# A change to a kernel

A Trainium2 kernel in Tile for eight cores. Each change is traced through the code before it is run; then its result is given, and at the end why.

## The inputs

From the reference program:

~~~python
D_MODEL = 2048
BATCH = 1
SEQ = 256
DEPTH = 2
CHUNK = 64
N_A_LAYERS = DEPTH // 2
N_B_LAYERS = DEPTH - N_A_LAYERS
POOL_WINDOWS = (2, 4, 8, 16)
N_POOL_GROUPS = len(POOL_WINDOWS)
POOL_GROUP = D_MODEL // N_POOL_GROUPS
N_HEADS = 8
HEAD_DIM = D_MODEL // (2 * N_HEADS)
V_HEAD_DIM = 2 * HEAD_DIM
ROT_DIM = HEAD_DIM // 4
ROPE_THETA = 500000.0
D_FF = 4 * D_MODEL
Q_BLOCK = 128
EPS = 1e-6
kernel_name = "yoco_pool_diffattn_encoder"
_drawn_inputs = setup_float32
def setup_float32(seed: int = 0) -> dict:
    key = jax.random.key(0)
    ks = jax.random.split(key, 16)
    f32 = jnp.float32
    nrm = lambda k, shape: jax.random.normal(k, shape, f32)
    x = nrm(ks[0], (BATCH, SEQ, D_MODEL))
    mix_norm = 1.0 + 0.02 * nrm(ks[1], (DEPTH, D_MODEL))
    mlp_norm = 1.0 + 0.02 * nrm(ks[2], (DEPTH, D_MODEL))
    pool_w = nrm(ks[3], (N_A_LAYERS, N_POOL_GROUPS, POOL_GROUP, POOL_GROUP)) * POOL_GROUP ** -0.5
    pool_scale = 1.0 + 0.02 * nrm(ks[4], (N_A_LAYERS, D_MODEL))
    kv_norm = 1.0 + 0.02 * nrm(ks[5], (D_MODEL,))
    w_kv = nrm(ks[6], (D_MODEL, 2 * D_MODEL)) * D_MODEL ** -0.5
    w_q = nrm(ks[7], (N_B_LAYERS, D_MODEL, D_MODEL)) * D_MODEL ** -0.5
    lam = 0.1 * nrm(ks[8], (N_B_LAYERS, 4, HEAD_DIM))
    subln = 1.0 + 0.02 * nrm(ks[9], (N_B_LAYERS, V_HEAD_DIM))
    w_o = nrm(ks[10], (N_B_LAYERS, D_MODEL, D_MODEL)) * D_MODEL ** -0.5
    w_mlp_in = nrm(ks[11], (DEPTH, D_MODEL, D_FF)) * D_MODEL ** -0.5
    w_mlp_out = nrm(ks[12], (DEPTH, D_FF, D_MODEL)) * D_FF ** -0.5
    final_norm = 1.0 + 0.02 * nrm(ks[13], (D_MODEL,))
    return {"x": x, "mix_norm": mix_norm, "mlp_norm": mlp_norm, "pool_w": pool_w,
            "pool_scale": pool_scale, "kv_norm": kv_norm, "w_kv": w_kv, "w_q": w_q,
            "lam": lam, "subln": subln, "w_o": w_o, "w_mlp_in": w_mlp_in,
            "w_mlp_out": w_mlp_out, "final_norm": final_norm}
def setup_float32(seed=0):
    import zlib
    import numpy as np
    out = dict(_drawn_inputs(seed))
    spreads = {}
    factors = {'mix_norm': 3.575,
     'mlp_norm': 2.721,
     'pool_scale': 3.861,
     'kv_norm': 6.576,
     'subln': 7.792,
     'final_norm': 2.789}
    for name, (base, spread) in spreads.items():
        noise = np.random.default_rng([zlib.crc32(name.encode()), seed]).standard_normal(out[name].shape)
        drawn = base * np.exp(spread * noise) if base else spread * noise
        out[name] = __import__('jax').numpy.asarray(drawn.astype(out[name].dtype))
    for name, factor in factors.items():
        out[name] = (out[name] * factor).astype(out[name].dtype)
    return out
def setup_inputs():
    return {k: jnp.asarray(v).astype(jnp.bfloat16) for k, v in setup_float32(0).items()}
~~~

## The kernel

This version passes the check below.

~~~python
import math
import ml_dtypes
import numpy as np
import concourse.bass as bass
from concourse import mybir
BF = mybir.dt.bfloat16
F32 = mybir.dt.float32
ACT = mybir.ActivationFunctionType
ALU = mybir.AluOpType
AX = mybir.AxisListType
X = ("core_a", "core_b", "hbm")
GROUPS = [list(range(8))]
D, S, P, NK = 2048, 256, 128, 16
EPS = 1e-6
LAM_INIT = 0.8 - 0.6 * math.exp(-0.3)
SM = 128.0 ** -0.5
WINDOWS = (2, 4, 8, 16)
NEG = -1e30
DEPTH = 4
def input_shard_spec():
    return {
        "pool_w": (None, None, None, ("core_b", "hbm")),
        "w_q": (None, None, X),
        "w_mlp_in": (None, None, X),
        "w_mlp_out": (None, X, None),
    }
def _consts():
    pm = np.zeros((4, P, 272), np.float64)
    for g, w in enumerate(WINDOWS):
        m = np.zeros((S, S))
        for s in range(S):
            lo = max(0, s - w + 1)
            m[lo:s + 1, s] = 1.0 / min(s + 1, w)
            m[s, s] -= 1.0
        pm[g, :, :144] = m[:P, :144]
        pm[g, :, 144:] = m[P:, P:]
    cb = np.zeros((P, 4, P), np.float64)
    cb[:, 0] = np.eye(P)
    for p in range(P):
        cb[(p + 16) % 32 if p < 32 else p, 1, p] = 1.0
    cb[0, 2, :64] = 1.0
    cb[0, 3, 64:] = NEG
    pos = np.arange(S, dtype=np.float64)
    inv = 500000.0 ** (-np.arange(0, 32, 2, dtype=np.float64) / 32)
    ang = (pos[:, None].astype(np.float32) * inv[None, :].astype(np.float32)).astype(np.float64)
    cs = np.ones((P, 2, S))
    cs[:, 1] = 0.0
    cs[:16, 0] = np.cos(ang).T
    cs[16:32, 0] = np.cos(ang).T
    cs[:16, 1] = -np.sin(ang).T
    cs[16:32, 1] = np.sin(ang).T
    bf = ml_dtypes.bfloat16
    return pm.astype(np.float32).astype(bf), cb.astype(np.float32).astype(bf), cs.astype(np.float32)
def kernel(tc, ins, outs):
    nc = tc.nc
    out = outs[0]
    pm_np, cb_np, cs_np = _consts()
    pm_d = nc.inline_tensor(pm_np, name="poolmat")
    cb_d = nc.inline_tensor(cb_np, name="cbf")
    cs_d = nc.inline_tensor(cs_np, name="ropecs")
    E = mybir.EngineType
    with (
        tc.sbuf_pool(name="w", bufs=1) as wp,
        tc.sbuf_pool(name="a", bufs=1) as ap,
        tc.sbuf_pool(name="t", bufs=2) as tp,
        tc.psum_pool(name="acc", bufs=4) as pacc,
        tc.psum_pool(name="ps", bufs=4) as pps,
    ):
        bufA = [ap.tile([P, 8, 2, P], BF, name=f"bufA{c}") for c in range(2)]
        bufB = [ap.tile([P, 8, 2, P], BF, name=f"bufB{c}") for c in range(2)]
        bufC = [ap.tile([P, 8, 2, P], BF, name=f"bufC{c}") for c in range(2)]
        bufF = [ap.tile([P, 8, 130], F32, name=f"fin_{c}") for c in range(2)]
        st = [[ap.tile([P, P], F32, name=f"st{i}_{h}") for h in range(2)] for i in range(3)]
        all_rx = bufA + bufB + bufC + bufF + st[0] + st[1] + st[2]
        for row in st:
            for t in row:
                nc.vector.memset(t[:], 0.0)
        with tc.collective(replica_groups=GROUPS, shared_outs=[t[:] for t in all_rx], sems=20) as cc:
            with tc.manual_schedule(engines={E.PE, E.DVE, E.Activation, E.Pool, E.SP}):
                _body(tc, ins, out, (pm_d, cb_d, cs_d), (wp, ap, tp, pacc, pps), (bufA, bufB, bufC, bufF, st), cc)
def _weave(stream, inserts):
    for i, fn in enumerate(stream):
        for extra in inserts.get(i, ()):
            extra()
        fn()
def _body(tc, ins, out, consts, pools, bufs, cc):
    nc = tc.nc
    pm_d, cb_d, cs_d = consts
    wp, ap, tp, pacc, pps = pools
    bufA, bufB, bufC, bufF, st = bufs
    sem_pool = iter(cc.sems)
    loads = []
    def wload(dst, src):
        ins_ = nc.sync.dma_start(out=dst, in_=src)
        if len(loads) >= DEPTH:
            tc.add_manual_dep(
                ins_.ins, loads[-DEPTH].ins.name,
                mybir.DependencyInfo(mybir.DependencyClass.Sync, mybir.DependencyReason.DATA),
                reason="bounded load queue",
            )
        loads.append(ins_)
        return ins_
    def gather(dst_ap, src_ap, pat):
        s_ = next(sem_pool)
        inc = cc.remote_dma_broadcast_einops(dst_ap, src_ap, remote_sem=s_, repeat=pat)
        cc.wait_inc(s_, inc, acquire=[dst_ap])
    def scatter(dst_ap, src_ap, pat):
        s_ = next(sem_pool)
        inc = cc.remote_dma_broadcast_einops(dst_ap, src_ap, remote_sem=s_, rearrange=pat)
        cc.wait_inc(s_, inc, acquire=[dst_ap])
    def acc_tile():
        return pacc.tile([P, 512], F32, name="acc")
    def ps_tile():
        return pps.tile([P, 512], F32, name="ps")
    def psb_tile():
        return pps.tile([P, 1024], BF, name="ps")
    def evac(i, dst, src):
        if i % 2 == 0:
            nc.vector.tensor_copy(dst, src)
        else:
            nc.scalar.copy(dst, src)
    def bc(ap_, n):
        return ap_.unsqueeze(1).to_broadcast([ap_.shape[0], n, ap_.shape[1]])
    pid_s = nc.sync.partition_id()
    pid_v = nc.vector.partition_id()
    ca_s = nc.sync.snap(pid_s // 4)
    ca_v = nc.vector.snap(pid_v // 4)
    x = ap.tile([P, 2, D], BF, name="x")
    def load_x(t):
        for half in range(2):
            sl = slice(half * 1024, (half + 1) * 1024)
            nc.sync.dma_start(out=x[:, t, sl], in_=ins["x"][0, t * P:(t + 1) * P, sl])
    cb = ap.tile([P, 4, P], BF, name="cb")
    growA = ap.tile([P, P], BF, name="growA")
    growB = ap.tile([P, P], BF, name="growB")
    nc.vector.memset(growA[:], 0.0)
    nc.vector.memset(growB[:], 0.0)
    def rows(nm):
        src = ins[nm]
        flat = src[:, :].flatten() if len(src.shape) == 2 else src[:]
        return flat.rearrange("(r c) -> r c", c=P)
    load_x(0)
    nc.scalar.dma_start(out=cb[:], in_=cb_d[:])
    nc.scalar.dma_start(out=growA[0:32, :], in_=rows("mix_norm"))
    nc.scalar.dma_start(out=growA[64:80, :], in_=rows("pool_scale"))
    nc.scalar.dma_start(out=growA[32:64, :], in_=rows("mlp_norm"))
    nc.scalar.preload_act_table_set("natural_log_exp_and_others")
    pm = ap.tile([P, 2, 272], BF, name="pm")
    pw = ap.tile([P, 2, 4, P], BF, name="pw")
    for c in range(2):
        nc.sync.dma_start(out=pm[:, c, :], in_=pm_d[bass.ds(ca_s + 2 * c, 1), :, :].rearrange("g p f -> p (g f)"))
    for c in range(2):
        nc.sync.dma_start(
            out=pw[:, c, :, :],
            in_=ins["pool_w"][0, bass.ds(ca_s + 2 * c, 1), :, :].rearrange("g (k p) n -> p (g k) n", p=P),
        )
    load_x(1)
    w_in0 = [wp.tile([P, 1024], BF, name=f"wA{k}", tag=f"wA{k}") for k in range(16)]
    w_out0 = [[wp.tile([P, 1024], BF, name=f"wB{c}_{f}", tag=f"wB{c}_{f}") for f in range(8)] for c in range(2)]
    w_kv = [wp.tile([P, 4, 2, 256], BF, name=f"wkv{i}") for i in range(4)]
    w_q = [wp.tile([P, 4, 256], BF, name=f"wq{i}") for i in range(4)]
    w_o = [wp.tile([P, 4, 2, P], BF, name=f"wo{i}") for i in range(4)]
    def load_in(tiles, l, ks):
        for k in ks:
            wload(tiles[k][:], ins["w_mlp_in"][l, k * P:(k + 1) * P, :])
    def load_out(tiles, l):
        for c in range(2):
            for f in range(8):
                wload(tiles[c][f][:], ins["w_mlp_out"][l, f * P:(f + 1) * P, c * 1024:(c + 1) * 1024])
    cs = ap.tile([32, 2, S], F32, name="cs")
    lamt = ap.tile([P, 4, P], BF, name="lamt")
    fg = ap.tile([P, 2, P], BF, name="fg")
    load_in(w_in0, 0, range(16))
    nc.sync.dma_start(out=growB[0:16, :], in_=rows("kv_norm"))
    nc.sync.dma_start(out=growB[32:34, :], in_=rows("subln"))
    load_out(w_out0, 0)
    nc.sync.dma_start(out=cs[:], in_=cs_d[0:32, :, :])
    nc.sync.dma_start(out=lamt[:], in_=ins["lam"][0, :, :].partition_broadcast(P))
    kv_r = ins["w_kv"][:, :].rearrange("(k p) n -> p k n", p=P)
    q_r = ins["w_q"][0, :, :].rearrange("(k p) n -> p k n", p=P)
    o_r = ins["w_o"][0, :, :].rearrange("(k p) n -> p k n", p=P)
    for i in range(4):
        ks = slice(4 * i, 4 * i + 4)
        for j in range(2):
            wload(w_kv[i][:, :, j, :], kv_r[:, ks, bass.ds(pid_s * 256 + j * D, 256)])
        wload(w_q[i][:], q_r[:, ks, :])
    for i in range(4):
        ks = slice(4 * i, 4 * i + 4)
        for c in range(2):
            wload(w_o[i][:, :, c, :], o_r[:, ks, bass.ds(pid_s * P + c * 1024, P)])
    for c in range(2):
        nc.sync.dma_start(out=fg[:, c, :], in_=ins["final_norm"][bass.ds(pid_s * P + c * 1024, P)].partition_broadcast(P))
    ident, perm, mkl, mkr = (cb[:, i, :] for i in range(4))
    ones_b = ap.tile([P, P], BF, name="ones_b")
    nc.vector.memset(ones_b[:], 1.0)
    ones_f = ap.tile([P, P], F32, name="ones_f")
    nc.vector.memset(ones_f[:], 1.0)
    eps_t = ap.tile([P, 1], F32, name="eps_t")
    nc.vector.memset(eps_t[:], EPS)
    xg = ap.tile([P, 2, 2, 512], BF, name="xg", tag="part0")
    xo = ap.tile([P, 2, 2, P], BF, name="xo")
    pooled = ap.tile([P, 2, 8, P], BF, name="pooled", tag="part1")
    pr = ap.tile([P, 2, 272], BF, name="pr")
    ssq = ap.tile([P, 2, 4], F32, name="ssq")
    rx0 = ap.tile([P, 2], F32, name="rx0")
    hA = [ap.tile([P, 2, P], F32, name=f"hA{h}") for h in range(2)]
    hB = [ap.tile([P, 2, P], F32, name=f"hB{h}") for h in range(2)]
    hC = [ap.tile([P, 2, P], F32, name=f"hC{h}") for h in range(2)]
    send = [ap.tile([P, 2, P], BF, name=f"send{h}") for h in range(2)]
    osend = [ap.tile([P, 2, P], BF, name=f"osend{h}") for h in range(2)]
    stat_send = [ap.tile([1, P], F32, name=f"stat_send{h}") for h in range(2)]
    G = ap.tile([P, P], F32, name="G")
    GB = ap.tile([P, P], F32, name="GB")
    gown = ap.tile([P, 16], F32, name="gown")
    gmix = ap.tile([P, 2, 4], F32, name="gmix")
    def x_copies(t):
        nc.vector.tensor_copy(xg[:, t], x[:, t].rearrange("p (c a n) -> p c a n", c=2, a=2)[:, :, bass.ds(ca_v, 1), :].rearrange("p c a n -> p c (a n)"))
        nc.vector.tensor_copy(xo[:, t], x[:, t].rearrange("p (c s n) -> p c s n", c=2, s=8)[:, :, bass.ds(pid_v, 1), :].rearrange("p c s n -> p c (s n)"))
    def x_ssq(t, cut):
        junk = tp.tile([P, 1024], BF, name="junk", bufs=1)
        junk2 = tp.tile([P, 1024], BF, name="junk2", bufs=1)
        nc.scalar.activation(junk[:], x[:, t, 0:1024], ACT.Square, accum_out=ssq[:, t, 0:1])
        nc.scalar.activation(junk[:, 0:cut - 1024], x[:, t, 1024:cut], ACT.Square, accum_out=ssq[:, t, 1:2])
        nc.vector.scalar_tensor_tensor(junk2[:, 0:D - cut], x[:, t, cut:D], 1.0, x[:, t, cut:D], ALU.mult, ALU.mult,
                                       accum_out=ssq[:, t, 2:3])
    def x_r(t):
        nc.vector.tensor_reduce(rx0[:, t:t + 1], ssq[:, t, 0:3], AX.X, ALU.add)
        nc.scalar.activation(rx0[:, t:t + 1], rx0[:, t:t + 1], ACT.Ln, scale=1.0 / D, bias=eps_t[:])
        nc.scalar.activation(rx0[:, t:t + 1], rx0[:, t:t + 1], ACT.Exp, scale=-0.5)
        sl = slice(0, 144) if t == 0 else slice(144, 272)
        nc.vector.tensor_scalar(pr[:, :, sl], pm[:, :, sl], rx0[:, t:t + 1], None, ALU.mult)
    xps = [None, None]
    def x_transpose(t):
        xps[t] = psb_tile()
        for c in range(2):
            nc.tensor.transpose(xps[t][:, c * P:(c + 1) * P], xo[:, t, c, :], ident)
    def x_hcopy(t):
        nc.vector.tensor_copy(hA[t][:].rearrange("p c s -> p (c s)"), xps[t][:, 0:256])
    def gains():
        gp = psb_tile()
        nc.tensor.transpose(gp[:, :P], growA[:], ident)
        nc.vector.tensor_copy(G[:], gp[:, :P])
        nc.vector.tensor_copy(gown[:], G[:].rearrange("p (g s) -> p g s", s=8)[:, :, bass.ds(pid_v, 1)].rearrange("p g s -> p (g s)"))
        nc.vector.tensor_copy(gmix[:], G[:, 0:16].rearrange("p (c a k) -> p c a k", c=2, a=2)[:, :, bass.ds(ca_v, 1), :].rearrange("p c a k -> p c (a k)"))
        for c in range(2):
            for k in range(4):
                nc.gpsimd.tensor_scalar(pw[:, c, k, :], pw[:, c, k, :], gmix[:, c, k:k + 1], None, ALU.mult)
    def pool_mm(t):
        for c in range(2):
            a = acc_tile()
            for k in range(4):
                xk = slice(k * P, (k + 1) * P)
                if t == 0:
                    nc.tensor.matmul(a[:, xk], lhsT=xg[:, 0, c, xk], rhs=pr[:, c, 0:128], start=k == 0, stop=k == 3,
                                     skip_group_check=True)
                else:
                    nc.tensor.matmul(a[:, xk], lhsT=xg[:, 1, c, xk], rhs=pr[:, c, 144:272], start=k == 0, stop=False,
                                     skip_group_check=True)
                    nc.tensor.matmul(a[:, k * P:k * P + 16], lhsT=xg[:, 0, c, xk], rhs=pr[:, c, 128:144], start=False,
                                     stop=k == 3, skip_group_check=True)
            evac(c, pooled[:, t, 4 * c:4 * c + 4, :].rearrange("p k s -> p (k s)"), a[:])
    def pool_y(t):
        y = ps_tile()
        for c in range(2):
            for k in range(4):
                nc.tensor.matmul(y[:, c * P:(c + 1) * P], lhsT=pw[:, c, k, :], rhs=pooled[:, t, 4 * c + k, :],
                                 start=(c == 0 and k == 0), stop=(c == 1 and k == 3))
        for c in range(2):
            nc.vector.scalar_tensor_tensor(hA[t][:, c, :], y[:, c * P:(c + 1) * P], gown[:, 8 + c:9 + c], hA[t][:, c, :],
                                           ALU.mult, ALU.add)
            if c == 0:
                nc.scalar.activation(send[t][:, c, :], hA[t][:, c, :], ACT.Copy, scale=gown[:, 4 + c:5 + c])
            else:
                nc.vector.tensor_scalar(send[t][:, c, :], hA[t][:, c, :], gown[:, 4 + c:5 + c], None, ALU.mult)
        gather(bufA[t][:].rearrange("p r c s -> p r (c s)"), send[t][:].rearrange("p c s -> p (c s)"), "R p f -> S p R f")
    def stat_send_part(h, i, t):
        sq = tp.tile([P, 2, P], BF, name="sq")
        nc.scalar.activation(sq[:], h[:], ACT.Square)
        sp = ps_tile()
        for c in range(2):
            nc.tensor.matmul(sp[:, :P], lhsT=ones_b[:], rhs=sq[:, c, :], start=c == 0, stop=c == 1)
        nc.scalar.copy(stat_send[t][:], sp[0:1, :P])
        gather(st[i][t][0:8, :], stat_send[t][:], "R p f -> S (R p) f")
    def stat_bcast(i, t, scale):
        sp = ps_tile()
        nc.tensor.matmul(sp[:, :P], lhsT=ones_f[:], rhs=st[i][t][:], start=True, stop=True)
        r = ap.tile([P, P], F32, name=f"rb{t}")
        nc.scalar.activation(r[:], sp[:, :P], ACT.Ln, scale=1.0 / D, bias=eps_t[:])
        nc.scalar.activation(r[:], r[:], ACT.Exp, scale=scale)
        return r
    def stat_natural(i, t, scale):
        sp = ps_tile()
        nc.tensor.matmul(sp[:, 0:1], lhsT=st[i][t][:], rhs=ones_f[:, 0:1], start=True, stop=True)
        r = ap.tile([P, 1], F32, name=f"rn{i}_{t}")
        nc.scalar.activation(r[:], sp[:, 0:1], ACT.Ln, scale=1.0 / D, bias=eps_t[:])
        nc.scalar.activation(r[:], r[:], ACT.Exp, scale=scale)
        return r
    def mlp_in_streams(w, hin, u):
        banks = []
        def mm(b, j, k):
            f = 4 * b + j
            nc.tensor.matmul(banks[b][:, j * P:(j + 1) * P], lhsT=w[k][:, f * P:(f + 1) * P], rhs=hin[:, k % 8, k // 8, :],
                             start=(j == 0 and k == 0), stop=(j == 3 and k == 15))
        def relu2(b):
            r = tp.tile([P, 512], BF, name="relu")
            nc.scalar.activation(r[:], banks[b][:], ACT.Relu)
            nc.vector.tensor_tensor(u[:, 4 * b:4 * b + 4, :].rearrange("p f s -> p (f s)"), r[:], r[:], ALU.mult)
        first = [lambda: banks.extend([acc_tile(), acc_tile()])]
        for k in range(8):
            for b in range(2):
                for j in range(4):
                    first.append(lambda b=b, j=j, k=k: mm(b, j, k))
        second = []
        for b in range(2):
            for k in range(8, 16):
                for j in range(4):
                    second.append(lambda b=b, j=j, k=k: mm(b, j, k))
            second.append(lambda b=b: relu2(b))
        return first, second
    def mlp_out0_stream(u, part, t):
        out_ = []
        box = [None]
        for q in range(4):
            c, s0 = q // 2, 4 * (q % 2)
            def new():
                box[0] = ps_tile()
            out_.append(new)
            for j in range(4):
                for f in range(8):
                    def mm(j=j, f=f, c=c, s0=s0):
                        nc.tensor.matmul(box[0][:, j * P:(j + 1) * P], lhsT=w_out0[c][f][:, (s0 + j) * P:(s0 + j + 1) * P],
                                         rhs=u[:, f, :], start=(j == 0 and f == 0), stop=(j == 3 and f == 7))
                    out_.append(mm)
            out_.append(lambda q=q, c=c, s0=s0: evac(q, part[:, s0:s0 + 4, c, :], box[0][:].rearrange("p (s n) -> p s n", n=P)))
        out_.append(lambda: scatter(bufB[t][:].rearrange("p r c s -> p r (c s)"), part[:].rearrange("p s c n -> p s (c n)"),
                                    "R p S f -> S p R f"))
        return out_
    rr = {}
    def sum0(t):
        z = ps_tile()
        for r in range(8):
            nc.tensor.matmul(z[:, :S], lhsT=ident, rhs=bufB[t][:, r].rearrange("p c s -> p (c s)"), start=r == 0, stop=r == 7)
        tmp = tp.tile([P, 2, P], F32, name="tmp")
        nc.vector.tensor_tensor(tmp[:], z[:, :S].rearrange("p (c s) -> p c s", c=2), bc(rr["m0", t][:], 2), ALU.mult)
        nc.vector.tensor_tensor(send[t][:], tmp[:], hA[t][:], ALU.add)
        gather(bufC[t][:].rearrange("p r c s -> p r (c s)"), send[t][:].rearrange("p c s -> p (c s)"), "R p f -> S p R f")
        nc.vector.tensor_tensor(hB[t][:], tmp[:], hA[t][:], ALU.add)
    x_copies(0)
    x_ssq(0, 1408)
    x_transpose(0)
    gains()
    x_r(0)
    x_hcopy(0)
    pool_mm(0)
    x_copies(1)
    pool_y(0)
    x_ssq(1, 1792)
    x_transpose(1)
    x_r(1)
    x_hcopy(1)
    pool_mm(1)
    stat_send_part(hA[0], 0, 0)
    pool_y(1)
    stat_send_part(hA[1], 0, 1)
    u0 = [ap.tile([P, 8, P], BF, name=f"u0_{t}", tag=f"u{t}") for t in range(2)]
    inA, inB = (mlp_in_streams(w_in0, bufA[t], u0[t]) for t in range(2))
    def gains2():
        gp = psb_tile()
        nc.tensor.transpose(gp[:, :P], growB[:], ident)
        nc.vector.tensor_copy(GB[:], gp[:, :P])
        nc.vector.tensor_scalar(gq[:], G[:, 16:32], SM, None, ALU.mult)
        nc.vector.tensor_scalar(gsub[:], GB[:, 32:34], 1.0 - LAM_INIT, None, ALU.mult)
    gq = ap.tile([P, 16], F32, name="gq")
    gsub = ap.tile([P, 2], F32, name="gsub")
    lprod = ap.tile([P, 2, P], F32, name="lprod")
    lred = ap.tile([P, 2], F32, name="lred")
    lamf = ap.tile([P, 1], F32, name="lamf")
    def lam():
        nc.vector.tensor_tensor(lprod[:], lamt[:, 0::2, :], lamt[:, 1::2, :], ALU.mult)
        nc.vector.tensor_reduce(lred[:], lprod[:], AX.X, ALU.add)
        nc.scalar.activation(lred[:], lred[:], ACT.Exp)
        nc.vector.tensor_tensor(lamf[:], lred[:, 0:1], lred[:, 1:2], ALU.subtract)
        nc.vector.tensor_scalar(lamf[:], lamf[:], LAM_INIT, None, ALU.add)
    def scale_w(i):
        for j in range(4):
            k = 4 * i + j
            wv = w_kv[i][:, j, :, :].rearrange("p a n -> p (a n)")
            nc.vector.tensor_scalar(wv, wv, GB[:, k:k + 1], None, ALU.mult)
            nc.vector.tensor_scalar(w_q[i][:, j, :], w_q[i][:, j, :], gq[:, k:k + 1], None, ALU.mult)
    def rr_set(nm, i, t, scale):
        rr[nm, t] = stat_bcast(i, t, scale)
    _weave(inA[0], {})
    _weave(inB[0], {})
    _weave(inA[1], {8: [lambda: rr_set("m0", 0, 0, -1.0)], 16: [lambda: rr_set("m0", 0, 1, -1.0)]})
    _weave(inB[1], {40: [gains2]})
    w_in1 = [wp.tile([P, 1024], BF, name=f"wA{k}x", tag=f"wA{k}") for k in range(16)]
    load_in(w_in1, 1, range(16))
    part = [ap.tile([P, 8, 2, P], BF, name=f"part{t}", tag=f"part{t}") for t in range(2)]
    _weave(mlp_out0_stream(u0[0], part[0], 0), {60: [lam]})
    _weave(mlp_out0_stream(u0[1], part[1], 1),
           {35: [lambda: scale_w(0)], 50: [lambda: sum0(0)], 75: [lambda: stat_send_part(send[0], 1, 0), lambda: scale_w(1)],
            105: [lambda: scale_w(2)]})
    w_out1 = [[wp.tile([P, 1024], BF, name=f"wB{c}_{f}x", tag=f"wB{c}_{f}") for f in range(8)] for c in range(2)]
    load_out(w_out1, 1)
    raw = [ap.tile([P, 4, P], BF, name=f"raw{t}") for t in range(2)]
    vs = ap.tile([P, 2, S], BF, name="vs")
    qk = [None, None]
    vb = [None, None]
    def qkv_stream(t):
        def mm(g, k):
            w = w_q[k // 4][:, k % 4, g * P:(g + 1) * P] if g < 2 else w_kv[k // 4][:, k % 4, 0, (g - 2) * P:(g - 1) * P]
            nc.tensor.matmul(qk[t][:, g * P:(g + 1) * P], lhsT=w, rhs=bufC[t][:, k % 8, k // 8, :],
                             start=(g == 0 and k == 0), stop=(g == 3 and k == 15))
        def vmm(k):
            nc.tensor.matmul(vb[t][:, :S], lhsT=bufC[t][:, k % 8, k // 8, :], rhs=w_kv[k // 4][:, k % 4, 1, :],
                             start=k == 0, stop=k == 15)
        def new():
            qk[t] = acc_tile()
            vb[t] = acc_tile()
        s_ = [new]
        for k in range(16):
            for g in range(4):
                s_.append(lambda g=g, k=k: mm(g, k))
        for k in range(16):
            s_.append(lambda k=k: vmm(k))
        return s_
    def rope_a(t):
        nc.vector.tensor_tensor(raw[t][:], qk[t][:].rearrange("p (g s) -> p g s", g=4), bc(rr["kv", t][:], 4), ALU.mult)
        t1 = tp.tile([32, 4, P], F32, name="t1", tag="junk", bufs=1)
        nc.gpsimd.tensor_tensor(t1[:], raw[t][0:32], bc(cs[:, 0, t * P:(t + 1) * P], 4), ALU.mult)
        rr["t1", t] = t1
    def rope_b(t):
        rot = ps_tile()
        nc.tensor.matmul(rot[:], lhsT=perm, rhs=raw[t][:].rearrange("p c s -> p (c s)"), start=True, stop=True)
        t2 = tp.tile([32, 4, P], F32, name="t2", tag="junk2", bufs=1)
        nc.vector.tensor_tensor(t2[:], rot[0:32, :].rearrange("p (g s) -> p g s", g=4), bc(cs[:, 1, t * P:(t + 1) * P], 4), ALU.mult)
        nc.vector.tensor_tensor(raw[t][0:32], rr["t1", t][:], t2[:], ALU.add)
    def v_evac(t):
        nc.scalar.activation(vs[:, t, :], vb[t][:, :S], ACT.Copy, scale=rr["kvn", t][:, 0:1])
    at = [ap.tile([P, (t + 1) * P], BF, name=f"at{t}") for t in range(2)]
    aT = [ap.tile([P, t + 1, P], BF, name=f"aT{t}") for t in range(2)]
    ob = [None, None]
    def scores(t):
        nk = (t + 1) * P
        sc = ps_tile()
        scv = sc[:].rearrange("p (c n) -> p c n", c=2)[:, :, 0:nk]
        for c in range(2):
            for kt in range(t + 1):
                nc.tensor.matmul(scv[:, c, kt * P:(kt + 1) * P], lhsT=raw[t][:, c, :], rhs=raw[kt][:, 2 + c, :],
                                 start=(c == 0 and kt == 0), stop=False, skip_group_check=True)
            nc.tensor.matmul(scv[:, c, nk - P:nk], lhsT=mkl, rhs=mkr, start=False, stop=c == 1, skip_group_check=True)
        mx = tp.tile([P, 2], F32, name="mx")
        nc.vector.tensor_reduce(mx[:], scv, AX.X, ALU.max, negate=True)
        ex = tp.tile([P, 2, S], F32, name="ex")
        zs = tp.tile([P, 2], F32, name="zs")
        for c in (1, 0):
            nc.scalar.activation(ex[:, c, 0:nk], scv[:, c, :], ACT.Exp, bias=mx[:, c:c + 1], accum_out=zs[:, c:c + 1])
        iz = tp.tile([P, 2], F32, name="iz")
        e1 = tp.tile([P, S], F32, name="e1")
        nc.vector.reciprocal(iz[:, 1:2], zs[:, 1:2])
        nc.vector.tensor_scalar(e1[:, 0:nk], ex[:, 1, 0:nk], iz[:, 1:2], lamf[:], ALU.mult, ALU.mult)
        nc.vector.reciprocal(iz[:, 0:1], zs[:, 0:1])
        nc.vector.scalar_tensor_tensor(at[t][:], ex[:, 0, 0:nk], iz[:, 0:1], e1[:, 0:nk], ALU.mult, ALU.subtract)
    def attn_tr(t):
        tps = psb_tile()
        for kt in range(t + 1):
            nc.tensor.transpose(tps[:, kt * P:(kt + 1) * P], at[t][:, kt * P:(kt + 1) * P], ident)
        nc.vector.tensor_copy(aT[t][:].rearrange("p k s -> p (k s)"), tps[:, 0:(t + 1) * P])
    def attn_o(t):
        ob[t] = ps_tile()
        for e in range(2):
            for kt in range(t + 1):
                nc.tensor.matmul(ob[t][:, e * P:(e + 1) * P], lhsT=vs[:, kt, e * P:(e + 1) * P], rhs=aT[t][:, kt, :],
                                 start=(e == 0 and kt == 0), stop=(e == 1 and kt == t), skip_group_check=True)
        osq = tp.tile([P, 2, P], BF, name="osq")
        nc.scalar.activation(osq[:].rearrange("p e s -> p (e s)"), ob[t][:, 0:S], ACT.Square)
        rr["osq", t] = osq
    def attn_n(t):
        osq = rr["osq", t]
        op_ = ps_tile()
        for e in range(2):
            nc.tensor.matmul(op_[:, :P], lhsT=ones_b[:], rhs=osq[:, e, :], start=e == 0, stop=e == 1)
        ro = tp.tile([P, P], F32, name="ro")
        nc.scalar.activation(ro[:], op_[:, :P], ACT.Ln, scale=1.0 / 256, bias=eps_t[:])
        nc.scalar.activation(ro[:], ro[:], ACT.Exp, scale=-0.5)
        for e in range(2):
            nc.vector.scalar_tensor_tensor(osend[t][:, e, :], ob[t][:, e * P:(e + 1) * P], gsub[:, e:e + 1], ro[:], ALU.mult, ALU.mult)
        gather(bufA[t][:].rearrange("p r c s -> p r (c s)"), osend[t][:].rearrange("p c s -> p (c s)"), "R p f -> S p R f")
    hBg = [ap.tile([P, 2, P], F32, name=f"hBg{t}") for t in range(2)]
    def make_hBg(t):
        for c in range(2):
            nc.vector.tensor_scalar(hBg[t][:, c, :], hB[t][:, c, :], gown[:, 6 + c:7 + c], None, ALU.mult)
    def wo(t):
        z = ps_tile()
        for c in range(2):
            for k in range(16):
                nc.tensor.matmul(z[:, c * P:(c + 1) * P], lhsT=w_o[k // 4][:, k % 4, c, :], rhs=bufA[t][:, k // 2, k % 2, :],
                                 start=(c == 0 and k == 0), stop=(c == 1 and k == 15))
        for c in range(2):
            nc.vector.scalar_tensor_tensor(send[t][:, c, :], z[:, c * P:(c + 1) * P], gown[:, 6 + c:7 + c], hBg[t][:, c, :],
                                           ALU.mult, ALU.add)
        gather(bufB[t][:].rearrange("p r c s -> p r (c s)"), send[t][:].rearrange("p c s -> p (c s)"), "R p f -> S p R f")
        nc.vector.tensor_tensor(hC[t][:].rearrange("p c s -> p (c s)"), z[:, :S], hB[t][:].rearrange("p c s -> p (c s)"), ALU.add)
    def kv_stats(t):
        rr_set("kv", 1, t, -0.5)
        rr["kvn", t] = stat_natural(1, t, -0.5)
    _weave(qkv_stream(0), {0: [lambda: scale_w(3)], 20: [lambda: kv_stats(0)], 40: [lambda: sum0(1)],
                           62: [lambda: stat_send_part(send[1], 1, 1)],
                           65: [lambda: rope_a(0)], 78: [lambda: rope_b(0)]})
    v_evac(0)
    make_hBg(0)
    _weave(qkv_stream(1), {12: [lambda: scores(0)], 25: [lambda: kv_stats(1)], 50: [lambda: attn_tr(0)],
                           56: [lambda: attn_o(0)], 64: [lambda: attn_n(0)], 66: [lambda: rope_a(1)], 79: [lambda: rope_b(1)]})
    v_evac(1)
    make_hBg(1)
    scores(1)
    wo(0)
    attn_tr(1)
    attn_o(1)
    attn_n(1)
    stat_send_part(hC[0], 2, 0)
    u1 = [ap.tile([P, 8, P], BF, name=f"u1_{t}", tag=f"u{t}") for t in range(2)]
    inA, inB = (mlp_in_streams(w_in1, bufB[t], u1[t]) for t in range(2))
    hn = [ap.tile([P, 2, P], F32, name=f"hn{t}", tag=f"hA{t}") for t in range(2)]
    ident_f = ap.tile([P, P], F32, name="ident_f")
    nc.vector.tensor_copy(ident_f[:], ident)
    def h_natural(t):
        hp = ps_tile()
        for c in range(2):
            nc.tensor.transpose(hp[:, c * P:(c + 1) * P], hC[t][:, c, :], ident_f[:])
        nc.vector.tensor_copy(hn[t][:].rearrange("p c n -> p (c n)"), hp[:, 0:S])
    def rn_set(t):
        rr["r3", t] = stat_natural(2, t, -1.0)
    part1 = [ap.tile([P, 8, 2, P], BF, name=f"part1{t}", tag=f"part{t}") for t in range(2)]
    fsend = [ap.tile([P, 130], F32, name=f"fsend{t}") for t in range(2)]
    fos = ap.tile([P, 2, 2, 8, P], BF, name="fos", tag="x")
    for t in range(2):
        nc.vector.memset(fsend[t][:], 0.0)
    def mlp_out1_stream(t):
        out_ = []
        box = [None]
        for q in range(4):
            c, s0 = q // 2, 4 * (q % 2)
            def new():
                box[0] = ps_tile()
            out_.append(new)
            for f in range(8):
                def mm(f=f, c=c, s0=s0):
                    nc.tensor.matmul(box[0][:], lhsT=u1[t][:, f, :], rhs=w_out1[c][f][:, s0 * P:(s0 + 4) * P],
                                     start=f == 0, stop=f == 7)
                out_.append(mm)
            out_.append(lambda q=q, c=c, s0=s0: evac(q, part1[t][:, s0:s0 + 4, c, :], box[0][:].rearrange("p (s n) -> p s n", n=P)))
        out_.append(lambda: scatter(bufC[t][:].rearrange("p r c s -> p r (c s)"), part1[t][:].rearrange("p s c n -> p s (c n)"),
                                    "R p S f -> S p R f"))
        return out_
    def sum1(t):
        z = ps_tile()
        for r in range(8):
            nc.tensor.matmul(z[:, :S], lhsT=ident, rhs=bufC[t][:, r].rearrange("p c s -> p (c s)"), start=r == 0, stop=r == 7)
        h4 = tp.tile([P, S], F32, name="h4")
        nc.vector.scalar_tensor_tensor(h4[:], z[:, :S], rr["r3", t][:, 0:1], hn[t][:].rearrange("p c n -> p (c n)"), ALU.mult, ALU.add)
        jk = tp.tile([P, S], BF, name="jk")
        nc.scalar.activation(jk[:], h4[:], ACT.Square, accum_out=fsend[t][:, 128:129])
        nc.vector.tensor_tensor(fsend[t][:, 0:128].bitcast(BF), h4[:], fg[:].rearrange("p c n -> p (c n)"), ALU.mult)
        gather(bufF[t][:], fsend[t][:], "R p f -> S p R f")
    def final(t):
        fr = tp.tile([P, 1], F32, name="fr")
        nc.vector.tensor_reduce(fr[:], bufF[t][:, :, 128:129].rearrange("p r o -> p (r o)"), AX.X, ALU.add)
        nc.scalar.activation(fr[:], fr[:], ACT.Ln, scale=1.0 / D, bias=eps_t[:])
        nc.scalar.activation(fr[:], fr[:], ACT.Exp, scale=-0.5)
        fo = fos[:, t]
        for c in range(2):
            src = bufF[t][:, :, c * 64:(c + 1) * 64].bitcast(BF)
            if c == 0:
                nc.vector.tensor_scalar(fo[:, c], src, fr[:], None, ALU.mult)
            else:
                nc.scalar.activation(fo[:, c], src, ACT.Copy, scale=fr[:])
        nc.sync.dma_start(out=out[0, t * P:(t + 1) * P, :], in_=fo[:].rearrange("p c r n -> p (c r n)"))
    _weave(inA[0], {24: [lambda: wo(1)], 40: [lambda: h_natural(0)]})
    _weave(inA[1], {8: [lambda: stat_send_part(hC[1], 2, 1)], 20: [lambda: rn_set(0)], 30: [lambda: h_natural(1)]})
    _weave(inB[0], {})
    _weave(inB[1], {20: [lambda: rn_set(1)]})
    _weave(mlp_out1_stream(0), {})
    _weave(mlp_out1_stream(1), {16: [lambda: sum1(0)], 34: [lambda: final(0)]})
    sum1(1)
    final(1)
~~~

## The check

Each version is built for the chip and then run in the instruction-level simulator with its race detector on. The run must end, and the outputs must be finite and agree with the reference within bounds. A version can fail by a data race, a semaphore race, a deadlock, NaN or inf, wrong values, a read of memory that it has not written, or a refusal by the build. The simulator fills memory that was never written with NaN and refuses most reads of bytes that still belong to an earlier tile. Tile gives a tile its slot at its first write; tiles of one tag take their slots in the order in which the code first writes them, while other ready work may be reordered; a deadlock over slots is found when the kernel is built.

## Change 1, to the kernel above

~~~diff
--- before.py
+++ after.py
@@ -16,7 +16,6 @@
 SM = 128.0 ** -0.5
 WINDOWS = (2, 4, 8, 16)
 NEG = -1e30
-DEPTH = 4
 def input_shard_spec():
     return {
         "pool_w": (None, None, None, ("core_b", "hbm")),
@@ -90,14 +89,18 @@
     bufA, bufB, bufC, bufF, st = bufs
     sem_pool = iter(cc.sems)
     loads = []
-    def wload(dst, src):
+    def after(ins_, dep):
+        tc.add_manual_dep(
+            ins_.ins, dep.ins.name,
+            mybir.DependencyInfo(mybir.DependencyClass.Sync, mybir.DependencyReason.DATA),
+            reason="load order",
+        )
+    def wload(dst, src, depth=4, dep=None):
         ins_ = nc.sync.dma_start(out=dst, in_=src)
-        if len(loads) >= DEPTH:
-            tc.add_manual_dep(
-                ins_.ins, loads[-DEPTH].ins.name,
-                mybir.DependencyInfo(mybir.DependencyClass.Sync, mybir.DependencyReason.DATA),
-                reason="bounded load queue",
-            )
+        if len(loads) >= depth:
+            after(ins_, loads[-depth])
+        if dep is not None:
+            after(ins_, dep)
         loads.append(ins_)
         return ins_
     def gather(dst_ap, src_ap, pat):
@@ -121,30 +124,37 @@
             nc.scalar.copy(dst, src)
     def bc(ap_, n):
         return ap_.unsqueeze(1).to_broadcast([ap_.shape[0], n, ap_.shape[1]])
+    x = ap.tile([P, 2, D], BF, name="x")
+    def load_x(t, half, eng):
+        sl = slice(half * 1024, (half + 1) * 1024)
+        eng.dma_start(out=x[:, t, sl], in_=ins["x"][0, t * P:(t + 1) * P, sl])
+    load_x(0, 0, nc.sync)
+    load_x(0, 1, nc.scalar)
     pid_s = nc.sync.partition_id()
     pid_v = nc.vector.partition_id()
     ca_s = nc.sync.snap(pid_s // 4)
     ca_v = nc.vector.snap(pid_v // 4)
-    x = ap.tile([P, 2, D], BF, name="x")
-    def load_x(t):
-        for half in range(2):
-            sl = slice(half * 1024, (half + 1) * 1024)
-            nc.sync.dma_start(out=x[:, t, sl], in_=ins["x"][0, t * P:(t + 1) * P, sl])
     cb = ap.tile([P, 4, P], BF, name="cb")
+    growM = ap.tile([P, P], BF, name="growM")
     growA = ap.tile([P, P], BF, name="growA")
     growB = ap.tile([P, P], BF, name="growB")
+    nc.vector.memset(growM[:], 0.0)
     nc.vector.memset(growA[:], 0.0)
     nc.vector.memset(growB[:], 0.0)
+    ones_b = ap.tile([P, P], BF, name="ones_b")
+    nc.vector.memset(ones_b[:], 1.0)
+    zrow = ap.tile([P, 512], BF, name="zrow")
+    nc.vector.memset(zrow[:], 0.0)
     def rows(nm):
         src = ins[nm]
         flat = src[:, :].flatten() if len(src.shape) == 2 else src[:]
         return flat.rearrange("(r c) -> r c", c=P)
-    load_x(0)
-    nc.scalar.dma_start(out=cb[:], in_=cb_d[:])
-    nc.scalar.dma_start(out=growA[0:32, :], in_=rows("mix_norm"))
-    nc.scalar.dma_start(out=growA[64:80, :], in_=rows("pool_scale"))
-    nc.scalar.dma_start(out=growA[32:64, :], in_=rows("mlp_norm"))
+    nc.scalar.dma_start(out=cb[:, 0, :], in_=cb_d[:, 0, :])
     nc.scalar.preload_act_table_set("natural_log_exp_and_others")
+    nc.scalar.dma_start(out=growM[0:32, :], in_=rows("mix_norm"))
+    load_x(1, 1, nc.scalar)
+    nc.gpsimd.dma_start(out=growA[32:48, :], in_=rows("pool_scale"))
+    nc.gpsimd.dma_start(out=growA[0:32, :], in_=rows("mlp_norm"))
     pm = ap.tile([P, 2, 272], BF, name="pm")
     pw = ap.tile([P, 2, 4, P], BF, name="pw")
     for c in range(2):
@@ -154,45 +164,47 @@
             out=pw[:, c, :, :],
             in_=ins["pool_w"][0, bass.ds(ca_s + 2 * c, 1), :, :].rearrange("g (k p) n -> p (g k) n", p=P),
         )
-    load_x(1)
+    load_x(1, 0, nc.sync)
     w_in0 = [wp.tile([P, 1024], BF, name=f"wA{k}", tag=f"wA{k}") for k in range(16)]
     w_out0 = [[wp.tile([P, 1024], BF, name=f"wB{c}_{f}", tag=f"wB{c}_{f}") for f in range(8)] for c in range(2)]
     w_kv = [wp.tile([P, 4, 2, 256], BF, name=f"wkv{i}") for i in range(4)]
     w_q = [wp.tile([P, 4, 256], BF, name=f"wq{i}") for i in range(4)]
     w_o = [wp.tile([P, 4, 2, P], BF, name=f"wo{i}") for i in range(4)]
-    def load_in(tiles, l, ks):
+    def load_in(tiles, l, ks, depth=4, dep=None):
         for k in ks:
-            wload(tiles[k][:], ins["w_mlp_in"][l, k * P:(k + 1) * P, :])
-    def load_out(tiles, l):
+            wload(tiles[k][:], ins["w_mlp_in"][l, k * P:(k + 1) * P, :], depth, dep)
+            dep = None
+    def load_out(tiles, l, depth=4):
         for c in range(2):
             for f in range(8):
-                wload(tiles[c][f][:], ins["w_mlp_out"][l, f * P:(f + 1) * P, c * 1024:(c + 1) * 1024])
+                wload(tiles[c][f][:], ins["w_mlp_out"][l, f * P:(f + 1) * P, c * 1024:(c + 1) * 1024], depth)
     cs = ap.tile([32, 2, S], F32, name="cs")
     lamt = ap.tile([P, 4, P], BF, name="lamt")
     fg = ap.tile([P, 2, P], BF, name="fg")
-    load_in(w_in0, 0, range(16))
-    nc.sync.dma_start(out=growB[0:16, :], in_=rows("kv_norm"))
-    nc.sync.dma_start(out=growB[32:34, :], in_=rows("subln"))
-    load_out(w_out0, 0)
-    nc.sync.dma_start(out=cs[:], in_=cs_d[0:32, :, :])
-    nc.sync.dma_start(out=lamt[:], in_=ins["lam"][0, :, :].partition_broadcast(P))
-    kv_r = ins["w_kv"][:, :].rearrange("(k p) n -> p k n", p=P)
-    q_r = ins["w_q"][0, :, :].rearrange("(k p) n -> p k n", p=P)
-    o_r = ins["w_o"][0, :, :].rearrange("(k p) n -> p k n", p=P)
-    for i in range(4):
-        ks = slice(4 * i, 4 * i + 4)
-        for j in range(2):
-            wload(w_kv[i][:, :, j, :], kv_r[:, ks, bass.ds(pid_s * 256 + j * D, 256)])
-        wload(w_q[i][:], q_r[:, ks, :])
-    for i in range(4):
-        ks = slice(4 * i, 4 * i + 4)
-        for c in range(2):
-            wload(w_o[i][:, :, c, :], o_r[:, ks, bass.ds(pid_s * P + c * 1024, P)])
-    for c in range(2):
-        nc.sync.dma_start(out=fg[:, c, :], in_=ins["final_norm"][bass.ds(pid_s * P + c * 1024, P)].partition_broadcast(P))
+    load_in(w_in0, 0, range(6))
+    def loads_0():
+        load_in(w_in0, 0, range(6, 16), dep=cc.last_trigger)
+        nc.sync.dma_start(out=cb[:, 1:4, :], in_=cb_d[:, 1:4, :])
+        nc.sync.dma_start(out=growB[0:16, :], in_=rows("kv_norm"))
+        nc.sync.dma_start(out=growB[32:34, :], in_=rows("subln"))
+        load_out(w_out0, 0)
+        nc.sync.dma_start(out=cs[:], in_=cs_d[0:32, :, :])
+        nc.sync.dma_start(out=lamt[:], in_=ins["lam"][0, :, :].partition_broadcast(P))
+        kv_r = ins["w_kv"][:, :].rearrange("(k p) n -> p k n", p=P)
+        q_r = ins["w_q"][0, :, :].rearrange("(k p) n -> p k n", p=P)
+        o_r = ins["w_o"][0, :, :].rearrange("(k p) n -> p k n", p=P)
+        for i in range(4):
+            ks = slice(4 * i, 4 * i + 4)
+            for j in range(2):
+                wload(w_kv[i][:, :, j, :], kv_r[:, ks, bass.ds(pid_s * 256 + j * D, 256)])
+            wload(w_q[i][:], q_r[:, ks, :])
+        for i in range(4):
+            ks = slice(4 * i, 4 * i + 4)
+            for c in range(2):
+                wload(w_o[i][:, :, c, :], o_r[:, ks, bass.ds(pid_s * P + c * 1024, P)])
+        for c in range(2):
+            nc.sync.dma_start(out=fg[:, c, :], in_=ins["final_norm"][bass.ds(pid_s * P + c * 1024, P)].partition_broadcast(P))
     ident, perm, mkl, mkr = (cb[:, i, :] for i in range(4))
-    ones_b = ap.tile([P, P], BF, name="ones_b")
-    nc.vector.memset(ones_b[:], 1.0)
     ones_f = ap.tile([P, P], F32, name="ones_f")
     nc.vector.memset(ones_f[:], 1.0)
     eps_t = ap.tile([P, 1], F32, name="eps_t")
@@ -210,23 +222,25 @@
     osend = [ap.tile([P, 2, P], BF, name=f"osend{h}") for h in range(2)]
     stat_send = [ap.tile([1, P], F32, name=f"stat_send{h}") for h in range(2)]
     G = ap.tile([P, P], F32, name="G")
+    GM = ap.tile([P, P], F32, name="GM")
     GB = ap.tile([P, P], F32, name="GB")
     gown = ap.tile([P, 16], F32, name="gown")
     gmix = ap.tile([P, 2, 4], F32, name="gmix")
     def x_copies(t):
         nc.vector.tensor_copy(xg[:, t], x[:, t].rearrange("p (c a n) -> p c a n", c=2, a=2)[:, :, bass.ds(ca_v, 1), :].rearrange("p c a n -> p c (a n)"))
         nc.vector.tensor_copy(xo[:, t], x[:, t].rearrange("p (c s n) -> p c s n", c=2, s=8)[:, :, bass.ds(pid_v, 1), :].rearrange("p c s n -> p c (s n)"))
-    def x_ssq(t, cut):
-        junk = tp.tile([P, 1024], BF, name="junk", bufs=1)
-        junk2 = tp.tile([P, 1024], BF, name="junk2", bufs=1)
-        nc.scalar.activation(junk[:], x[:, t, 0:1024], ACT.Square, accum_out=ssq[:, t, 0:1])
-        nc.scalar.activation(junk[:, 0:cut - 1024], x[:, t, 1024:cut], ACT.Square, accum_out=ssq[:, t, 1:2])
-        nc.vector.scalar_tensor_tensor(junk2[:, 0:D - cut], x[:, t, cut:D], 1.0, x[:, t, cut:D], ALU.mult, ALU.mult,
+    junk = tp.tile([P, 2048], BF, name="junk0", bufs=1)
+    def x_ssq_act(t, cut):
+        nc.scalar.activation(junk[:, 0:1024], x[:, t, 0:1024], ACT.Square, accum_out=ssq[:, t, 0:1])
+        nc.scalar.activation(junk[:, 1024:cut], x[:, t, 1024:cut], ACT.Square, accum_out=ssq[:, t, 1:2])
+    def x_ssq_dve(t, cut):
+        nc.vector.scalar_tensor_tensor(junk[:, cut:D], x[:, t, cut:D], 1.0, x[:, t, cut:D], ALU.mult, ALU.mult,
                                        accum_out=ssq[:, t, 2:3])
     def x_r(t):
         nc.vector.tensor_reduce(rx0[:, t:t + 1], ssq[:, t, 0:3], AX.X, ALU.add)
         nc.scalar.activation(rx0[:, t:t + 1], rx0[:, t:t + 1], ACT.Ln, scale=1.0 / D, bias=eps_t[:])
         nc.scalar.activation(rx0[:, t:t + 1], rx0[:, t:t + 1], ACT.Exp, scale=-0.5)
+    def x_pr(t):
         sl = slice(0, 144) if t == 0 else slice(144, 272)
         nc.vector.tensor_scalar(pr[:, :, sl], pm[:, :, sl], rx0[:, t:t + 1], None, ALU.mult)
     xps = [None, None]
@@ -236,15 +250,23 @@
             nc.tensor.transpose(xps[t][:, c * P:(c + 1) * P], xo[:, t, c, :], ident)
     def x_hcopy(t):
         nc.vector.tensor_copy(hA[t][:].rearrange("p c s -> p (c s)"), xps[t][:, 0:256])
-    def gains():
+    def gains_mix():
+        gp = psb_tile()
+        nc.tensor.transpose(gp[:, :P], growM[:], ident)
+        nc.vector.tensor_copy(GM[:], gp[:, :P])
+        nc.vector.tensor_copy(gmix[:], GM[:, 0:16].rearrange("p (c a k) -> p c a k", c=2, a=2)[:, :, bass.ds(ca_v, 1), :].rearrange("p c a k -> p c (a k)"))
+    def pw_scale(c, eng):
+        for k in range(4):
+            eng.tensor_scalar(pw[:, c, k, :], pw[:, c, k, :], gmix[:, c, k:k + 1], None, ALU.mult)
+    def gains_own():
         gp = psb_tile()
         nc.tensor.transpose(gp[:, :P], growA[:], ident)
         nc.vector.tensor_copy(G[:], gp[:, :P])
-        nc.vector.tensor_copy(gown[:], G[:].rearrange("p (g s) -> p g s", s=8)[:, :, bass.ds(pid_v, 1)].rearrange("p g s -> p (g s)"))
-        nc.vector.tensor_copy(gmix[:], G[:, 0:16].rearrange("p (c a k) -> p c a k", c=2, a=2)[:, :, bass.ds(ca_v, 1), :].rearrange("p c a k -> p c (a k)"))
-        for c in range(2):
-            for k in range(4):
-                nc.gpsimd.tensor_scalar(pw[:, c, k, :], pw[:, c, k, :], gmix[:, c, k:k + 1], None, ALU.mult)
+        nc.vector.tensor_copy(gown[:, 4:12], G[:, 0:64].rearrange("p (g s) -> p g s", s=8)[:, :, bass.ds(pid_v, 1)].rearrange("p g s -> p (g s)"))
+    def warm(n):
+        d = ps_tile()
+        for _ in range(n):
+            nc.tensor.matmul(d[:], lhsT=ones_b[:], rhs=zrow[:], start=True, stop=True)
     def pool_mm(t):
         for c in range(2):
             a = acc_tile()
@@ -345,30 +367,36 @@
         nc.vector.tensor_tensor(send[t][:], tmp[:], hA[t][:], ALU.add)
         gather(bufC[t][:].rearrange("p r c s -> p r (c s)"), send[t][:].rearrange("p c s -> p (c s)"), "R p f -> S p R f")
         nc.vector.tensor_tensor(hB[t][:], tmp[:], hA[t][:], ALU.add)
+    warm(10)
     x_copies(0)
-    x_ssq(0, 1408)
+    x_ssq_act(0, 1408)
+    x_ssq_dve(0, 1408)
     x_transpose(0)
-    gains()
+    gains_mix()
+    x_hcopy(0)
     x_r(0)
-    x_hcopy(0)
+    pw_scale(1, nc.gpsimd)
+    pw_scale(0, nc.vector)
+    x_pr(0)
     pool_mm(0)
     x_copies(1)
+    gains_own()
+    x_ssq_act(1, 1408)
     pool_y(0)
-    x_ssq(1, 1792)
+    loads_0()
+    x_ssq_dve(1, 1408)
     x_transpose(1)
     x_r(1)
     x_hcopy(1)
+    x_pr(1)
     pool_mm(1)
-    stat_send_part(hA[0], 0, 0)
-    pool_y(1)
-    stat_send_part(hA[1], 0, 1)
     u0 = [ap.tile([P, 8, P], BF, name=f"u0_{t}", tag=f"u{t}") for t in range(2)]
     inA, inB = (mlp_in_streams(w_in0, bufA[t], u0[t]) for t in range(2))
     def gains2():
         gp = psb_tile()
         nc.tensor.transpose(gp[:, :P], growB[:], ident)
         nc.vector.tensor_copy(GB[:], gp[:, :P])
-        nc.vector.tensor_scalar(gq[:], G[:, 16:32], SM, None, ALU.mult)
+        nc.vector.tensor_scalar(gq[:], GM[:, 16:32], SM, None, ALU.mult)
         nc.vector.tensor_scalar(gsub[:], GB[:, 32:34], 1.0 - LAM_INIT, None, ALU.mult)
     gq = ap.tile([P, 16], F32, name="gq")
     gsub = ap.tile([P, 2], F32, name="gsub")
@@ -389,19 +417,19 @@
             nc.vector.tensor_scalar(w_q[i][:, j, :], w_q[i][:, j, :], gq[:, k:k + 1], None, ALU.mult)
     def rr_set(nm, i, t, scale):
         rr[nm, t] = stat_bcast(i, t, scale)
-    _weave(inA[0], {})
+    _weave(inA[0], {16: [lambda: pool_y(1)], 28: [lambda: stat_send_part(hA[0], 0, 0)], 50: [lambda: stat_send_part(hA[1], 0, 1)]})
     _weave(inB[0], {})
     _weave(inA[1], {8: [lambda: rr_set("m0", 0, 0, -1.0)], 16: [lambda: rr_set("m0", 0, 1, -1.0)]})
     _weave(inB[1], {40: [gains2]})
     w_in1 = [wp.tile([P, 1024], BF, name=f"wA{k}x", tag=f"wA{k}") for k in range(16)]
-    load_in(w_in1, 1, range(16))
+    load_in(w_in1, 1, range(16), depth=2)
     part = [ap.tile([P, 8, 2, P], BF, name=f"part{t}", tag=f"part{t}") for t in range(2)]
     _weave(mlp_out0_stream(u0[0], part[0], 0), {60: [lam]})
     _weave(mlp_out0_stream(u0[1], part[1], 1),
            {35: [lambda: scale_w(0)], 50: [lambda: sum0(0)], 75: [lambda: stat_send_part(send[0], 1, 0), lambda: scale_w(1)],
             105: [lambda: scale_w(2)]})
     w_out1 = [[wp.tile([P, 1024], BF, name=f"wB{c}_{f}x", tag=f"wB{c}_{f}") for f in range(8)] for c in range(2)]
-    load_out(w_out1, 1)
+    load_out(w_out1, 1, depth=2)
     raw = [ap.tile([P, 4, P], BF, name=f"raw{t}") for t in range(2)]
     vs = ap.tile([P, 2, S], BF, name="vs")
     qk = [None, None]
@@ -426,13 +454,13 @@
         return s_
     def rope_a(t):
         nc.vector.tensor_tensor(raw[t][:], qk[t][:].rearrange("p (g s) -> p g s", g=4), bc(rr["kv", t][:], 4), ALU.mult)
-        t1 = tp.tile([32, 4, P], F32, name="t1", tag="junk", bufs=1)
+        t1 = tp.tile([32, 4, P], F32, name="t1", bufs=1)
         nc.gpsimd.tensor_tensor(t1[:], raw[t][0:32], bc(cs[:, 0, t * P:(t + 1) * P], 4), ALU.mult)
         rr["t1", t] = t1
     def rope_b(t):
         rot = ps_tile()
         nc.tensor.matmul(rot[:], lhsT=perm, rhs=raw[t][:].rearrange("p c s -> p (c s)"), start=True, stop=True)
-        t2 = tp.tile([32, 4, P], F32, name="t2", tag="junk2", bufs=1)
+        t2 = tp.tile([32, 4, P], F32, name="t2", bufs=1)
         nc.vector.tensor_tensor(t2[:], rot[0:32, :].rearrange("p (g s) -> p g s", g=4), bc(cs[:, 1, t * P:(t + 1) * P], 4), ALU.mult)
         nc.vector.tensor_tensor(raw[t][0:32], rr["t1", t][:], t2[:], ALU.add)
     def v_evac(t):
@@ -549,7 +577,14 @@
                     nc.tensor.matmul(box[0][:], lhsT=u1[t][:, f, :], rhs=w_out1[c][f][:, s0 * P:(s0 + 4) * P],
                                      start=f == 0, stop=f == 7)
                 out_.append(mm)
-            out_.append(lambda q=q, c=c, s0=s0: evac(q, part1[t][:, s0:s0 + 4, c, :], box[0][:].rearrange("p (s n) -> p s n", n=P)))
+            def ev(q=q, c=c, s0=s0):
+                if q < 3:
+                    evac(q, part1[t][:, s0:s0 + 4, c, :], box[0][:].rearrange("p (s n) -> p s n", n=P))
+                else:
+                    for v in range(2):
+                        evac(v, part1[t][:, s0 + 2 * v:s0 + 2 * v + 2, c, :],
+                             box[0][:, v * S:(v + 1) * S].rearrange("p (s n) -> p s n", n=P))
+            out_.append(ev)
         out_.append(lambda: scatter(bufC[t][:].rearrange("p r c s -> p r (c s)"), part1[t][:].rearrange("p s c n -> p s (c n)"),
                                     "R p S f -> S p R f"))
         return out_
@@ -569,18 +604,20 @@
         nc.scalar.activation(fr[:], fr[:], ACT.Ln, scale=1.0 / D, bias=eps_t[:])
         nc.scalar.activation(fr[:], fr[:], ACT.Exp, scale=-0.5)
         fo = fos[:, t]
-        for c in range(2):
-            src = bufF[t][:, :, c * 64:(c + 1) * 64].bitcast(BF)
-            if c == 0:
-                nc.vector.tensor_scalar(fo[:, c], src, fr[:], None, ALU.mult)
-            else:
-                nc.scalar.activation(fo[:, c], src, ACT.Copy, scale=fr[:])
-        nc.sync.dma_start(out=out[0, t * P:(t + 1) * P, :], in_=fo[:].rearrange("p c r n -> p (c r n)"))
+        view = fo[:].rearrange("p c r n -> p (c r n)")
+        src = bufF[t][:, :, 0:128].bitcast(BF).rearrange("p r (c n) -> p c r n", c=2)
+        nc.vector.tensor_scalar(fo[:, 0], src[:, 0], fr[:], None, ALU.mult)
+        nc.scalar.activation(fo[:, 1, 5:8], src[:, 1, 5:8], ACT.Copy, scale=fr[:])
+        nc.sync.dma_start(out=out[0, t * P:(t + 1) * P, 0:1024], in_=view[:, 0:1024])
+        nc.vector.tensor_scalar(fo[:, 1, 0:5], src[:, 1, 0:5], fr[:], None, ALU.mult)
+        nc.scalar.dma_start(out=out[0, t * P:(t + 1) * P, 1024:D], in_=view[:, 1024:D])
     _weave(inA[0], {24: [lambda: wo(1)], 40: [lambda: h_natural(0)]})
     _weave(inA[1], {8: [lambda: stat_send_part(hC[1], 2, 1)], 20: [lambda: rn_set(0)], 30: [lambda: h_natural(1)]})
     _weave(inB[0], {})
     _weave(inB[1], {20: [lambda: rn_set(1)]})
     _weave(mlp_out1_stream(0), {})
-    _weave(mlp_out1_stream(1), {16: [lambda: sum1(0)], 34: [lambda: final(0)]})
+    _weave(mlp_out1_stream(1), {16: [lambda: sum1(0)]})
+    final(0)
+    warm(10)
     sum1(1)
     final(1)
~~~

### Trace

1. Hunks in order.
- `DEPTH` goes; `wload` gains `depth=4, dep=None`, with `after` adding the Sync edge.
- `x` is loaded in quarters on SP and ACT, two before `partition_id`.
- `growM`, `zrow` are new; `ones_b` moves up; `cb` loads in two parts; `growA` rows are re-laid and loaded from Pool.
- `w_in0` 6..15 and the prologue loads after them move into `loads_0`, behind `cc.last_trigger`.
- `GM` is new; `junk` is one [P, 2048] tile, name `junk0`, `bufs=1`; `x_ssq`, `x_r`, `gains` are split; `warm` adds PE work in a "ps" bank.
- Prologue order changes; `pool_y(1)` and both layer-0 stat sends move into `inA[0]`; `gq` reads `GM`.
- Second-layer loads use `depth=2`.
- `t1`, `t2` lose tags "junk" and "junk2".
- The `q == 3` evacuation is split in two; `final` is split in pieces, with two output DMAs; `warm(10)` follows `final(0)`.

2. `wload`. With depth 4, load 4 waits on load 0; with depth 2, load n waits on load n-2. All edges point back to earlier loads. `load_in(..., dep=cc.last_trigger)` passes `dep` only for k=6, then sets it to None. Is there a cycle? The trigger set by `pool_y(0)` needs `send[0]`, hence `x[:,0]`, `pm`, `pw`, `growM`, `growA` and `ident`. All of those are issued before `loads_0` on their queues, so SP waiting at k=6 holds back none of them. The definition of `last_trigger` is not printed.

3. `x`. Quarters (0,0) SP, (0,1) ACT, (1,1) ACT, (1,0) SP cover all of [P, 2, 2048]. Every reader has a writer.

4. Gains. `growM[0:32]` holds mix_norm, so `GM[:, 0:16]` is layer 0 and `GM[:, 16:32]` is layer 1; `gmix` and `gq` read exactly those. `growA[0:32]` holds mlp_norm and 32:48 holds pool_scale. The view of `G[:, 0:64]` with s=8 gives g=0..7, stored in `gown[:, 4:12]`: mlp layer 0 in 4,5, layer 1 in 6,7, pool_scale in 8,9. Readers use `4 + c`, `6 + c` and `8 + c`, so they match. Columns 0:4 stay unwritten; is anything reading them? No printed line does. Rows past the loads are zero by memset, so the transposes carry no NaN.

5. `cb`. `ident` is plane 0, loaded first on ACT. Planes 1..3 come in `loads_0`, before `rope_b` and `scores` in code order. That order is tracked per tile access.

6. `warm`. `ones_b` [128,128] and `zrow` [128,512] are both memset earlier; the output is 512 fp32, one bank. Ten start/stop matmuls overwrite it, and PE writes land in order. Nobody reads `d`. The "ps" tag has four slots, and before the second `warm` all earlier users but the first `warm`'s unread tile have readers already issued. No slot can be held for ever.

7. `junk`. ACT writes 0:1024 and 1024:1408, DVE writes 1408:2048. For t=1 the same engines rewrite the same ranges. Closed. `ssq[:, t, 0:3]` is fully written before `x_r(t)`.

8. Prologue. `pw_scale(1)` on Pool and `pw_scale(0)` on DVE touch SBUF only and disjoint c. `x_pr` comes after `x_r` and before `pool_mm`; `pool_mm(1)` needs `pr` 128:144, written at t=0 by the slice 0:144. `gains_own` precedes `pool_y(0)`, which reads `gown`.

9. `inA[0]` with `pool_y(1)` at 16. Matmuls 1..15 wait for `bufA[0]`, whose sends on every core precede them, so cores cannot block one another. Acc tiles: two each from `pool_mm(0)`, `pool_mm(1)`, inA, inB; four slots suffice, since the pooled copies free the early ones without PE help. The stat sends at 28 and 50 precede `rr_set` in `inA[1]`. The number of `next(sem_pool)` calls is unchanged.

10. The split evacuation at q=3. DVE reads columns 0:256 and ACT 256:512 of one bank. The Trainium skill on PSUM says two engines reading one bank and quadrant at once raise a collision. Does anything order them? They access one tile, and Tile serializes any same-bank pair of engines within a tensor. That closes it.

11. `final`. `src` is bf16 [p, 2, 8, 128]; c=0 is fp32 words 0:64, as formerly. DVE writes `fo[:, 0]` and r 0:5 of c=1, ACT writes r 5:8. The second DMA is after all its writers. `fos` under tag "x" follows the last `x` read.

12. Space. Added: `zrow` 1024, `growM` 256, `GM` 512. "junk" and "junk2" were 2048 each and housed `t1` and `t2`; now `junk0` 4096, `t1` 2048 and `t2` 2048 stand apart, 4096 more. Growth is 5888 bytes per partition, so the total is needed.
- Pool w: wA 32768, wB 32768, wkv 16384, wq 8192, wo 8192: 98304.
- Pool a: bufA/B/C 24576, fin 8320, st 3072, x 8192, cb 1024, grow 768, ones_b 256, zrow 1024, pm 1088, pw 2048, cs 2048, lamt 1024, fg 512, ones_f 512, eps 32: 54496. part0 and part1 8192, xo 1024, pr 1088, ssq and rx0 64, hA/hB/hC 6144, send/osend/stat_send 3072, G/GM/GB 1536, gown and gmix 96: 75712. u 4096, gq/gsub/lred/lamf 160, lprod 1024, rb 1024, rn 128, raw 2048, vs 1024, at and aT 1536, hBg 2048, ident_f 512, fsend 1088: 90400.
- Pool t: junk0 4096, t1 and t2 4096, sq 1024, relu 2048, tmp 2048, ex 4096, e1 2048, osq 1024, ro 1024, h4 2048, jk 1024, mx/zs/iz/fr 256: 24832.
Sum: 98304 + 90400 + 24832 = 213536.

13. Against what limit? The Trainium skill on SBUF gives 224 KiB active less 16 KiB of descriptor scratch, about 208 KiB = 212992. The sum is 544 bytes over. Could the 32-byte padding be the cause? Without it, fsend falls by 48 and the small tiles by about 440, leaving about 213048, still 56 over. Before the change the sum was 207648, which fits. All three pools are open together and each tag has its own slots, so no printed line recovers the bytes. `stat_send` and `t1` use few partitions but reserve their bytes on all.

14. Weighing. Dataflow, slots, semaphores and bank use close in steps 2 to 11. The one failure met is space, raised at build time before anything runs. The margin is small and the skill's figure is approximate, so certainty is limited. Forecast: the build refuses the kernel for lack of SBUF. Should the true limit be slightly larger, the version would pass, with the split evacuation as its riskiest access, closed by Tile's same-bank ordering.

Verdict before the run: the build refuses it (chance of passing: 36 in 100).

### Result

The version was refused by the build.

~~~text
ValueError: Not enough space for pool "t" with 24.25 kb per partition, max_allocated=0 in MemoryType.SB. There was 23.5625 kb per partition left
Pool allocated at kernel.py:75
~~~

## Trying a fix

Steps 12 and 13 found it: pool "t" at 24.25 kb is their 24832 bytes, against 23.5625 kb left, so 704 bytes are missing. Untagging `t1` set it off. A repair must free 704; `t1` in the dead `junk0` slot frees 2048 and keeps the merged `junk`.

~~~diff
--- before.py
+++ after.py
@@ -455,5 +455,5 @@
     def rope_a(t):
         nc.vector.tensor_tensor(raw[t][:], qk[t][:].rearrange("p (g s) -> p g s", g=4), bc(rr["kv", t][:], 4), ALU.mult)
-        t1 = tp.tile([32, 4, P], F32, name="t1", bufs=1)
+        t1 = tp.tile([32, 4, P], F32, name="t1", tag="junk0", bufs=1)
         nc.gpsimd.tensor_tensor(t1[:], raw[t][0:32], bc(cs[:, 0, t * P:(t + 1) * P], 4), ALU.mult)
         rr["t1", t] = t1
~~~

Pool "t" falls to 22.25 kb, 1.3125 kb inside what is left. `junk` is last written in `x_ssq_dve(1)`, well before `rope_a(0)` first writes `t1`, and `t2` keeps its own slot, so one buffer cannot deadlock. The shared slot only adds a wait of Pool on old ACT and DVE writes. The remaining risk is a fault that the refusal hid, such as in the load order behind `cc.last_trigger`. Chance of passing: 86 in 100.

The patched version passed the check.

The run confirms that the shortage is gone and that no other fault was hidden behind it for the check; the patched version was not run on a chip. The patch cures the fault, giving up only `t1`'s own slot. "Untagging `t1` set it off" is too narrow: it takes 2048 of a growth of 5888 bytes. Without the 1792 added in `a`, the 4096 added in `t` would have fitted.

## Why change 1 failed

The rule that decides is that every tag reserves its `bufs` slots, each at the size of its largest tile, for as long as the pool is open; it follows from how Tile shares slots by tag.

Before the change, `t1` and `t2` lay in the slots of "junk" and "junk2", so `t` took 20736 bytes of 25920 left. The 5184 to spare are less than the 5888 that the change adds.

On a chip. The build refuses this version, so no program exists and nothing reaches a chip.

The trace in hindsight. The forecast was right, and by the true cause. Steps 12 and 13 decided it, and both hold: the total for `t` is exact to the byte.

The sum for `w` and `a` recounts to 188704. With 24128 left, the budget in force is 212832, which is 160 below the 212992 that step 13 took from the skill's approximate figure; the shortfall is therefore 704, where the trace's budget gave 544. What takes the 160 is not printed. The exact match also settles the padding doubt of step 13, since `t` unpadded would be 24632.

Step 2 rests on `cc.last_trigger`, whose definition is left out, and step 5 on the builder's tracking. The lines of steps 2 to 11 were never run in the refused version. The patched version, which differs from it only in the tag of `t1`, passed the check with those lines.

To carry over. When a change splits tiles off a shared tag, or adds or enlarges tiles or raises `bufs` in pools that are open together, sum every tag as padded size times `bufs` in bytes and set the total against about 208 KiB per partition, treating a margin of a few hundred bytes as unsafe.
